# A change to a kernel

A Trainium2 kernel in raw Bass. Each change is traced through the code before it is run; then its result is given, and at the end why.

## The inputs

From the reference program:

~~~python
D_MODEL = 1024
BATCH = 1
SEQ = 256
DEPTH = 2
MIX_WIDTH = D_MODEL
HEAD_DIM = 64
ATTN_WIDTH = D_MODEL // 2
N_Q_HEADS = ATTN_WIDTH // HEAD_DIM
N_KV_HEADS = N_Q_HEADS // 4
KV_WIDTH = N_KV_HEADS * HEAD_DIM
WINDOW = 128
BLOCK = 128
ROPE_THETA = 500000.0
ROPE_DIM = HEAD_DIM // 4
CONV_WIDTH = D_MODEL // 4
CONV_K = 3
POOL_WIDTH = D_MODEL // 4
POOL_WINDOWS = (2, 4, 8, 16)
POOL_GROUP = POOL_WIDTH // len(POOL_WINDOWS)
IN_WIDTH = ATTN_WIDTH + 2 * KV_WIDTH + 3 * CONV_WIDTH + POOL_WIDTH
IN_SPLITS = (ATTN_WIDTH,
             ATTN_WIDTH + KV_WIDTH,
             ATTN_WIDTH + 2 * KV_WIDTH,
             ATTN_WIDTH + 2 * KV_WIDTH + CONV_WIDTH,
             ATTN_WIDTH + 2 * KV_WIDTH + 2 * CONV_WIDTH,
             ATTN_WIDTH + 2 * KV_WIDTH + 3 * CONV_WIDTH)
PEER_HEADS = 8
PEER_NKEYS = 128
PEER_EXPERTS = PEER_NKEYS * PEER_NKEYS
PEER_QDIM = 256
PEER_TOPK = 16
PEER_CHUNK = 128
EPS = 1e-6
MASK_VALUE = -1e30
N_A_LAYERS = DEPTH // 2
D_FF = 2816
def setup_inputs(seed=0):
    out = dict(first_inputs(seed))
    for name, value in second_inputs(seed + 1).items():
        if name != "x":
            out[name + "_2"] = value
    return out
def setup_inputs(seed=0):
    import zlib
    import numpy as np
    out = dict(_drawn_inputs(seed))
    spreads = {}
    factors = {'norm1_g': 2.974,
     'norm2_g': 22.135,
     'q_norm_g': 8.0,
     'k_norm_g': 8.0,
     'attn_sink': 8.0,
     'rg_b_a_2': 64.0,
     'rg_b_x_2': 53.217,
     'pool_scale': 3.328,
     'ffn1_pre_g_2': 7.647,
     'ffn1_post_g_2': 8.0,
     'mix_pre_g_2': 4.591,
     'mix_post_g_2': 5.218,
     'ffn2_pre_g_2': 7.686,
     'ffn2_post_g_2': 8.0,
     'rg_conv_b_2': 2.679,
     'kv_norm_g_2': 6.375}
    for name, (base, spread) in spreads.items():
        noise = np.random.default_rng([zlib.crc32(name.encode()), seed]).standard_normal(out[name].shape)
        drawn = base * np.exp(spread * noise) if base else spread * noise
        out[name] = __import__('jax').numpy.asarray(drawn.astype(out[name].dtype))
    for name, factor in factors.items():
        out[name] = (out[name] * factor).astype(out[name].dtype)
    return out
~~~

## The kernel

This version passes the check below. Parts that the changes do not touch are left out, as marked.

~~~python
from contextlib import ExitStack
import numpy as np
import concourse.bass as bass
from concourse import mybir
ALU = mybir.AluOpType
ACT = mybir.ActivationFunctionType
F32 = mybir.dt.float32
F32R = mybir.dt.float32r
I32 = mybir.dt.int32
U32 = mybir.dt.uint32
AX_X = mybir.AxisListType.X
P = 128
SEQ = 256
D = 1024
KC = D // P
# ... lines 16 to 19 left out
LEAST = -3.0e38
HEAD = 64
# ... lines 22 to 24 left out
ROPE = HEAD // 4
# ... lines 26 to 31 left out
EXPERT_HEADS = 8
KEYS = 128
EXPERTS = KEYS * KEYS
TOPK = 16
UNITS = TILES * EXPERT_HEADS
U_SLOTS = 8
V_SLOTS = 16
GRP = 8
D_FF = 2816
FF_CHUNKS = D_FF // P
D_RNN = 1344
RC = 112
R_CHUNKS = D_RNN // RC
# ... lines 45 to 48 left out
SLOTS = 4
SLOT = 4096
N = 512
def program(nc, A, out):
    with ExitStack() as ctx:
        def sb(name, shape, dt=F32):
            return ctx.enter_context(nc.sbuf_tensor(name, shape, dt))
        def sem(name):
            return ctx.enter_context(nc.semaphore(name))
# ... lines 58 to 62 left out
        junk = h_ext[:, TILES * D:]
        gain_pre = sb("gain_pre", [P, D])
        gain_post = sb("gain_post", [P, D])
        ident = sb("ident", [P, P])
# ... lines 67 to 71 left out
        iota16 = sb("iota16", [P, TOPK])
# ... lines 73 to 88 left out
        keys_raw = sb("keys_raw", [P, 2, KEYS])
        keysT = sb("keysT", [P, 2, KEYS])
        sink = sb("sink", [P, Q_HEADS])
        ada_bias = sb("ada_bias", [8, 2, 384])
        expert_base = sb("expert_base", [P, 1])
# ... lines 94 to 105 left out
        best = sb("best", [P, 2, TOPK])
        best_i = sb("best_i", [P, 2, TOPK], U32)
        best_f = sb("best_f", [P, 2, TOPK])
        place = sb("place", [P, TOPK], U32)
        place2 = sb("place2", [P, 2, TOPK], U32)
        place_f = sb("place_f", [P, 2, TOPK])
        chosen = sb("chosen", [P, 2, TOPK])
        expert_f = sb("expert_f", [P, TOPK])
        expert = sb("expert", [P, 2, TOPK], U32)
        top = sb("top", [P, 2, TOPK])
        neg_top = sb("neg_top", [P, 2, 1])
        gate_e = sb("gate_e", [P, 2, TOPK])
# ... lines 118 to 123 stand in the diff
        rnn_cols = sb("rnn_cols", [RC, 8, R_CHUNKS])
        decay = sb("decay", [RC, 6, R_CHUNKS])
        decay_neg = sb("decay_neg", [RC, R_CHUNKS])
        decay_pos = sb("decay_pos", [RC, R_CHUNKS])
        wf = sb("wf", [P, KC, HEADS2])
        bf = sb("bf", [1, HEADS2])
# ... lines 130 to 135 left out
        AT_ARENA = AT_HT + KC * SEQ
        def overlay(name, at, shape, dt=F32):
            with ExitStack() as scope:
                if at:
                    scope.enter_context(nc.sbuf_tensor("below_" + name, [P, at], F32))
# ... lines 141 to 146 left out
        class Carve:
            def __init__(self, start=0):
                self.at = start
            def __call__(self, size, pattern=None, **kw):
                part = arena[:, self.at:self.at + size]
                self.at += size
                assert self.at <= ARENA, self.at
# ... lines 154 to 157 left out
        shared = c1.at
# ... lines 159 to 174 left out
        qk_sq = h_ext[:, ROPE_N:ROPE_N + TILES * QK * HEAD].rearrange("p (t h d) -> p t h d", t=TILES, h=QK)
        rope_t = h_ext[:, 0:4 * TILES * QK * ROPE // 2].rearrange("p (n t h d) -> p n t h d", n=4, t=TILES, h=QK)
        scores = h_ext[:, 0:2 * GROUP * SEQ].rearrange("p (b i t) -> p b i t", b=2, i=GROUP)
        c2 = Carve(shared)
        qpT = c2(4 * SEQ, "p (b c t) -> p b c t", b=2, c=2)
        half_s = c2(2 * KEYS, "p (h k) -> p h k", h=2)
# ... lines 181 to 187 stand in the diff
        key_s = arena[:, 0:UNITS * 2 * KEYS].rearrange("p (n h k) -> p n h k", n=UNITS, h=2)
        v_ring = ring[:, :, :].rearrange("p s (b d) -> p (s b) d", d=D)
        ADA_N = 384
        ADA_TURNS = 6 * D // (SLOTS * ADA_N)
        BLK = 256
        ROWS = KC * BLK // D
        ada_hi = [overlay(f"ada_hi{u}", AT_ARENA + ARENA - (SLOTS - (u + 1) % SLOTS) * KC * ADA_N, [P, KC * ADA_N], F32R) for u in range(SLOTS)]
        IN_HI = ARENA - SLOTS * KC * BLK
        in_hi = [overlay(f"in_hi{u}", AT_ARENA + IN_HI + u * KC * BLK, [P, KC * BLK], F32R) for u in range(SLOTS)]
        U_AT = c2.at - U_SLOTS * D
        u_opened_by = [EXPERT_HEADS - SLOTS + max(0, (U_AT + (k + 1) * D - 1 - IN_HI) // (KC * BLK)) for k in range(U_SLOTS)]
# ... lines 199 to 214 left out
        rec_at = c3.at
# ... lines 216 to 252 left out
        slot_free = [sem(f"slot_free{i}") for i in range(SLOTS)]
# ... lines 254 to 281 left out
        key_s_ready = sem("key_s_ready")
        expert_ready = sem("expert_ready")
        top_ready, gate_ready = sem("top_ready"), sem("gate_ready")
        u_in = [sem(f"u_in{i}") for i in range(U_SLOTS)]
        u_free = sem("u_free")
        v_in = [sem(f"v_in{i}") for i in range(V_SLOTS)]
# ... lines 288 to 293 stand in the diff
        hT_split = sem("hT_split")
        w_hi_ready, w_split = sem("w_hi_ready"), sem("w_split")
        gu_done, silu_ready, ff_ready = sem("gu_done"), sem("silu_ready"), sem("ff_ready")
        rnn_rows_in, rnn_turned, rnn_cols_ready = sem("rnn_rows_in"), sem("rnn_turned"), sem("rnn_cols_ready")
        rnn_zeroed, rnn_w_in = sem("rnn_zeroed"), sem("rnn_w_in")
        lam_abs, lam_exp, decay_ready = sem("lam_abs"), sem("lam_exp"), sem("decay_ready")
# ... lines 300 to 309 left out
        act_steps, dve_steps, pool_steps = sem("act_steps"), sem("dve_steps"), sem("pool_steps")
        def fan(eng, s):
            eng.drain().then_inc(s, 1)
        class Count:
            def __init__(self):
                self.value = 0
            def next(self):
                self.value += 1
                return self.value
            def reset(self):
                value, self.value = self.value, 0
                assert value
                return value
        FF_NAMES = [("ffn1", 0), ("ffn2", 0), ("ffn1", 1), ("ffn2", 1)]
        first = {}
        at = 0
# ... lines 326 to 341 left out
        def _(sp):
            sp.dma_start(c_rows[:], A["c"].rearrange("o (k p) -> (o k) p", p=P)).then_inc(c_loaded, 16)
            sp.dma_start(pos_i[:], A["positions"].rearrange("o (t p) -> (o t) p", p=P)).then_inc(pos_loaded, 16)
            def load(n, parts, given=slot_in):
                sp.wait_ge(slot_free[n % SLOTS], 1)
                sp.sem_inc(slot_free[n % SLOTS], -1)
                for off, rows, k, m, src in parts:
                    sp.dma_start(ring[0:rows, n % SLOTS, off:off + k * m].rearrange("p (k m) -> p k m", k=k), src).then_inc(given[n % SLOTS], 16)
            with sp.Fori(0, DEPTH) as l:
# ... lines 351 to 355 left out
                def load_gain(name, gain, given, free):
                    sp.wait_ge(free, 1)
                    sp.sem_inc(free, -1)
                    sp.dma_start(gain[:], A[name][bass.ds(l, 1)].to_broadcast([P, D])).then_inc(given, 16)
# ... lines 360 to 362 left out
                sp.dma_start(mix_rows[0:6, :], A["conv_w"][bass.ds(l, 1)].rearrange("o k (c p) -> (o k c) p", p=P)).then_inc(pe_params, 16)
                sp.dma_start(mix_rows[6:8, :], A["pool_scale"][bass.ds(l, 1)].rearrange("o (c p) -> (o c) p", p=P)).then_inc(pe_params, 16)
                sp.dma_start(keys_raw[:], A["peer_keys"][bass.ds(l, 1)].rearrange("o s k d -> k (o s) d")).then_inc(pe_params, 16)
# ... lines 366 to 368 left out
                for part in range(2):
                    sp.dma_start(ada_bias[4 * part:4 * part + 4],
                                 A["b_ada"][bass.ds(l, 1)].rearrange("o (h i u n) -> h (o u) i n", h=2, u=4, n=ADA_N)[part]).then_inc(bias_in, 16)
# ... lines 372 to 378 left out
                sp.dma_start(qk_gain[:, 0:Q_HEADS, :], A["q_norm_g"][bass.ds(l, 1)].unsqueeze(1).to_broadcast([P, Q_HEADS, HEAD])).then_inc(dve_params, 16)
                sp.dma_start(qk_gain[:, Q_HEADS:QK, :], A["k_norm_g"][bass.ds(l, 1)].unsqueeze(1).to_broadcast([P, KV_HEADS, HEAD])).then_inc(dve_params, 16)
                sp.dma_start(sink[:], A["attn_sink"][bass.ds(l, 1)].to_broadcast([P, Q_HEADS])).then_inc(dve_params, 16)
# ... lines 382 to 390 left out
            def gain(name, layer, pre):
# ... lines 392 to 394 left out
                sp.dma_start((gain_pre if pre else gain_post)[:], src.to_broadcast([P, D])).then_inc(pre_in if pre else post_in, 16)
# ... lines 396 to 419 left out
            for u in range(R_CHUNKS):
                at = (u + R_CHUNKS // 2) % R_CHUNKS * 2 * RC
# ... lines 422 to 448 left out
        def _(pool):
# ... lines 450 to 500 left out
            with pool.Fori(0, DEPTH) as l:
# ... lines 502 to 526 left out
                for n, w in enumerate(WINDOWS):
                    left, right = (1, 0) if w == 2 else (w // 4, w // 4)
# ... lines 529 to 600 left out
        def _(act):
# ... lines 602 to 641 left out
            def high(n, hi, width, dmas=1):
# ... lines 643 to 645 left out
                a.activation(hi[slot][:, 0:width], ring[:, slot, 0:width], ACT.Copy).then_inc(w_hi_ready, 1)
            def bank(j):
                return WORK + j % 4
            def softmax_exps(n_units, S, sinks):
                units = attention_units(not sinks)
                a.activation(table_use[:], eps[:], ACT.Exp).then_inc(act_steps, 1)
                act.wait_ge(act_steps, steps.next())
                for u in range(n_units):
# ... lines 654 to 659 left out
                    for i in range(GROUP):
                        ins = a.activation(S[:, b, i, 0:keys], S[:, b, i, 0:keys], ACT.Exp, bias=neg_max[:, b, i:i + 1],
                                           accum_out=row_sum[:, u % 4, i:i + 1])
# ... lines 663 to 665 left out
                    for half in range(2):
                        act.wait_ge(p_turned, 1)
                        act.sem_inc(p_turned, -1)
                        a.activation(turned[:, 4 * half:4 * half + 4, :], ps[:, half, :].rearrange("p (i t) -> p i t", t=P),
                                     ACT.Copy).then_inc(pT_ready, 1)
# ... lines 671 to 675 left out
            with act.Fori(0, DEPTH) as l:
# ... lines 677 to 683 left out
                def mod_block(i, u):
                    act.wait_ge(job_done, 1)
                    act.sem_inc(job_done, -1)
                    act.sem_inc(slot_free[u], 1)
                    a.activation(mod.rearrange("p s d -> p (s d)")[:, bass.ds(i * (4 * ADA_N) + u * ADA_N, ADA_N)], ps[:, bank(u), 0:ADA_N],
                                 ACT.Copy).then_inc(job_taken, 1)
# ... lines 690 to 706 left out
                act.sem_inc(act_steps, -steps.reset())
                fan(act, mod_ready)
                job = 0
                for b in range(8):
                    for t in range(2):
                        act.wait_ge(job_done, 1)
                        act.sem_inc(job_done, -1)
                        if t == 1:
                            act.sem_inc(slot_free[b % SLOTS], 1)
# ... lines 716 to 724 left out
                        a.activation(dst, src, ACT.Copy).then_inc(job_taken, 1)
# ... lines 726 to 730 left out
                    if b == 3:
                        act.wait_ge(head_sq_ready, 1)
                        act.sem_inc(head_sq_ready, -1)
                        a.activation(head_rms[:], head_sq[:], ACT.Sqrt, bias=eps[:], scale=1.0 / HEAD).then_inc(head_rms_ready, 1)
                fan(act, zc_ready)
                for t in range(TILES):
                    act.wait_ge(qk_turned, 1)
                    act.sem_inc(qk_turned, -1)
                    for s in range(KV_HEADS):
                        rows = slice(HEAD * s, HEAD * s + HEAD)
                        a.activation(qTz[rows, GROUP * s:GROUP * s + GROUP, t * P:(t + 1) * P],
                                     ps[rows, WORK + t, :].rearrange("p (c t) -> p c t", t=P), ACT.Copy, scale=HEAD ** -0.5)
                act.wait_ge(qk_turned, 1)
                act.sem_inc(qk_turned, -1)
                a.activation(kT, ps[:, WORK + 2, 0:SEQ], ACT.Copy).then_inc(qkT_ready, 1)
# ... lines 746 to 748 left out
                for cc in range(2):
                    a.activation(mixT[:, 6 + cc, :], ps[:, WORK + 2, cc * SEQ:(cc + 1) * SEQ], ACT.Copy, scale=mix_cols[:, 6 + cc:7 + cc])
                for t in range(TILES):
                    act.wait_ge(attn_turned, 1)
                    act.sem_inc(attn_turned, -1)
                    a.activation(mixT[:, 0:4, t * P:(t + 1) * P], ps[:, WORK + t, :].rearrange("p (c t) -> p c t", t=P),
                                 ACT.Copy).then_inc(mixT_ready, 1)
                a.activation(table_use[:], eps[:], ACT.Sqrt).then_inc(act_steps, 1)
                act.wait_ge(act_steps, steps.next())
                norm_x_tile(0)
                high(0, in_hi, KC * BLK)
                high(1, in_hi, KC * BLK)
                norm_x_tile(1)
                act.sem_inc(act_steps, -steps.reset())
                evacuate_hT(hT_hi)
                def key_products(head):
                    act.wait_ge(job_done, 1)
                    act.sem_inc(job_done, -1)
# ... lines 767 to 773 stand in the diff
                        act.sem_inc(job_done, -1)
                        if c == 1 and head < EXPERT_HEADS - SLOTS:
                            act.sem_inc(slot_free[head % SLOTS], 1)
                        if c == 1 and head >= EXPERT_HEADS - SLOTS:
                            act.sem_inc(experts_open, 1)
                        ins = a.activation(qpT[:, head % 2, c, :], ps[:, bank(query_job(head, c)), 0:SEQ], ACT.Copy)
                        ins.then_inc(job_taken, 1)
                    fan(act, queries_ready)
                    if head + 2 < EXPERT_HEADS:
                        high(head + 2, in_hi, KC * BLK)
# ... lines 784 to 809 stand in the diff
                high(n, w_hi_slots, KC * BLK)
            def high_rnn(n):
                slot = n % SLOTS
                act.wait_ge(slot_in[slot], 16)
                act.sem_inc(slot_in[slot], -16)
                rows, width = (P, RNN_IN) if n < first["rnn_out"] else (RC, D)
                a.activation(rnn_hi[0:rows, slot, 0:width], ring[0:rows, slot, 0:width], ACT.Copy).then_inc(w_hi_ready, 1)
            def feed_forward(f, ahead):
# ... lines 818 to 828 left out
                with act.Fori(0, (FF_CHUNKS - 2) // SLOTS) as i:
# ... lines 830 to 842 left out
            a.activation(rnn_cols[:].rearrange("p k c -> p (k c)"), ps[0:RC, 0, 0:8 * R_CHUNKS], ACT.Copy).then_inc(rnn_cols_ready, 1)
            act.wait_ge(lam_abs, 1)
            act.sem_inc(lam_abs, -1)
            a.activation(decay[:, 1, :], decay[:, 0, :], ACT.Exp, scale=-1.0).then_inc(lam_exp, 1)
            job = 0
            def evacuate(j, dst, function, gate_half=False):
# ... lines 849 to 852 left out
                if j % 2 == 1:
                    act.sem_inc(slot_free[block % SLOTS], 1)
# ... lines 855 to 862 left out
            def gates(s):
# ... lines 864 to 871 left out
                act.wait_ge(act_steps, steps.next())
                for j in range(3 * s, 3 * s + 3):
                    ins = a.activation(decay_a[:, j, :], gate_r[:, j, :], ACT.Exp, scale=decay_neg[:, j:j + 1])
                ins.then_inc(act_steps, 1)
                act.wait_ge(act_steps, steps.next())
# ... lines 877 to 904 left out
            act.wait_ge(act_steps, steps.next())
# ... lines 906 to 915 left out
            act.sem_inc(act_steps, -steps.reset())
# ... lines 917 to 922 left out
            a.activation(f_tok[:], ps[:, bank(0), 0:TILES * HEADS2], ACT.Copy).then_inc(f_ready, 1)
# ... lines 924 to 926 left out
            a.activation(logs[:, 1, :], logs[:, 0, :], ACT.Exp, scale=-1.0).then_inc(f_exp, 1)
# ... lines 928 to 945 left out
            a.activation(c_pad[:, :, 0:HEADS2], ps[:, 0, 0:TILES * HEADS2].rearrange("p (t h) -> p t h", t=TILES), ACT.Copy,
                         scale=-1.0).then_inc(c_ready, 1)
# ... lines 948 to 956 left out
            for j in range(8):
# ... lines 958 to 961 left out
                for s in range(2):
                    rows, head = slice(HEAD * s, HEAD * s + HEAD), 2 * j + s
# ... lines 964 to 977 left out
        def _(pe):
# ... lines 979 to 1200 left out
            def feed_forward(f):
# ... lines 1202 to 1234 left out
                before = down_parts(n, FF_CHUNKS % 2)
# ... lines 1236 to 1370 left out
        def _(dve):
# ... lines 1372 to 1398 left out
            half = ROPE // 2
# ... lines 1400 to 1434 left out
            def low(n, hi, width):
                slot = n % SLOTS
                dve.wait_ge(w_hi_ready, 1)
                dve.sem_inc(w_hi_ready, -1)
                v.tensor_tensor(ring_lo[:, slot, 0:width], ring[:, slot, 0:width], hi[slot][:, 0:width].bitcast(F32),
                                ALU.subtract).then_inc(w_split, 1)
# ... lines 1441 to 1476 left out
            def softmax_rows(second):
                units = attention_units(second)
                S = scores2 if second else scores
                def rows(u):
# ... lines 1481 to 1497 left out
                    v.tensor_reduce(row_max[:, b, :], S[:, b, :, 0:n], AX_X, ALU.max).then_inc(dve_steps, 1)
# ... lines 1499 to 1506 left out
                def close(u):
# ... lines 1508 to 1511 left out
                    if not second:
                        v.tensor_tensor(row_sum[:, u % 4, :], row_sum[:, u % 4, :], sink_e[:, u % 4, :], ALU.add).then_inc(dve_steps, 1)
                        dve.wait_ge(dve_steps, steps.next())
                    v.reciprocal(row_inv[:, b, :], row_sum[:, u % 4, :]).then_inc(dve_steps, 1)
# ... lines 1516 to 1519 left out
                    v.tensor_tensor(dst.rearrange("p (i d) -> p i d", d=HEAD),
                                    ps[:, 2 + b, 0:GROUP * HEAD].rearrange("p (i d) -> p i d", d=HEAD),
                                    row_inv[:, b, :].unsqueeze(2).to_broadcast([P, GROUP, HEAD]), ALU.mult).then_inc(attn_done, 1)
# ... lines 1523 to 1528 left out
                dve.sem_inc(dve_steps, -steps.reset())
            with dve.Fori(0, DEPTH) as l:
                v.tensor_scalar(expert_base[:], expert_base[:], float(EXPERTS), None, ALU.add).then_inc(dve_steps, 1)
# ... lines 1532 to 1541 left out
                v.scalar_tensor_tensor(mod[:, 1, :], mod[:, 1, :], 1.0, gain_pre[:], ALU.add, ALU.mult).then_inc(dve_steps, 1)
                dve.wait_ge(dve_steps, steps.next())
                dve.sem_inc(pre_free, 1)
                for t in range(TILES):
# ... lines 1546 to 1549 left out
                    v.tensor_tensor(h[:, t, :], h[:, t, :], mod[:, 0, :], ALU.add).then_inc(h_ready, 1)
# ... lines 1551 to 1561 left out
                v.scalar_tensor_tensor(mod[:, 4, :], mod[:, 4, :], 1.0, gain_post[:], ALU.add, ALU.mult).then_inc(dve_steps, 1)
# ... lines 1563 to 1567 left out
                v.reciprocal(window_share[:], window_count[:]).then_inc(share_ready, 1)
# ... lines 1569 to 1576 left out
                v.tensor_reduce(head_sq[:], qk_sq[:], AX_X, ALU.add).then_inc(head_sq_ready, 1)
# ... lines 1578 to 1580 left out
                v.reciprocal(head_rms[:], head_rms[:]).then_inc(dve_steps, 1)
                dve.wait_ge(dve_steps, steps.next())
                v.tensor_tensor(qk[:], qk[:], head_rms[:].unsqueeze(3).to_broadcast([P, TILES, QK, HEAD]), ALU.mult).then_inc(dve_steps, 1)
# ... lines 1584 to 1590 left out
                first_half, second_half = qk[:, :, :, 0:half], qk[:, :, :, half:ROPE]
                cos = cosine[:].unsqueeze(2).to_broadcast([P, TILES, QK, half])
                sin = sine[:].unsqueeze(2).to_broadcast([P, TILES, QK, half])
# ... lines 1594 to 1598 left out
                v.tensor_tensor(second_half, rope_t[:, 2], rope_t[:, 3], ALU.add).then_inc(qk_done, 1)
                softmax_rows(False)
                for t in range(TILES):
                    dve.wait_ge(rows_done, 1)
                    dve.sem_inc(rows_done, -1)
                    if t == TILES - 1:
                        dve.sem_inc(slot_free[SLOTS - 1], 1)
# ... lines 1606 to 1722 stand in the diff
                dve.wait_ge(y_ready, 1)
                dve.sem_inc(y_ready, -1)
                for one in slot_free[SLOTS // 2:]:
                    dve.sem_inc(one, 1)
                add_gated(1, 5)
                fan(dve, acc_read)
                dve.sem_inc(dve_steps, -steps.reset())
            def low_ff(n):
                low(n, w_hi_slots, FF_SLOT)
            def low_block(n):
                low(n, w_hi_slots, KC * BLK)
            def feed_forward(f, ahead, give=x_ready):
                n0 = first[f"ff{f}"]
                def gated(b):
# ... lines 1737 to 1749 left out
                with dve.Fori(0, (FF_CHUNKS - 2) // SLOTS) as i:
                    for u in range(SLOTS):
                        gated(u % 2)
                        low_ff(n0 + 2 + u)
                    dve.sem_inc(dve_steps, -steps.reset())
                for u in range(2):
                    gated(u)
                    if ahead is not None:
                        ahead(n0 + FF_CHUNKS + u)
                dve.sem_inc(dve_steps, -steps.reset())
                add_normed(0.5, give)
            def log1p_series(t, total):
                v.tensor_scalar(t[2], t[1], 2.0, None, ALU.add).then_inc(dve_steps, 1)
                dve.wait_ge(dve_steps, steps.next())
                v.reciprocal(t[2], t[2]).then_inc(dve_steps, 1)
# ... lines 1765 to 1771 left out
                for n in range(total - 1, 0, -1):
                    v.scalar_tensor_tensor(t[5], t[5], 1.0 / (2 * n + 1), t[4], ALU.add, ALU.mult).then_inc(dve_steps, 1)
                    dve.wait_ge(dve_steps, steps.next())
                v.scalar_tensor_tensor(t[5], t[5], 1.0, t[3], ALU.add, ALU.mult).then_inc(dve_steps, 1)
# ... lines 1776 to 1806 left out
            v.tensor_tensor(decay[:, 0, :], decay[:, 0, :], decay[:, 5, :], ALU.add).then_inc(dve_steps, 1)
# ... lines 1808 to 1825 left out
            def squares(s):
# ... lines 1827 to 1833 left out
                v.scalar_tensor_tensor(gate_r[:, c], rec[:, c], 1.0, gate_r[:, c], ALU.add, ALU.mult).then_inc(root_in, 1)
# ... lines 1835 to 1942 left out
~~~

## The check

Each version is built for the chip and then run in the instruction-level simulator with its race detector on. The run must end, and the outputs must be finite and agree with the reference within bounds. A version can fail by a data race, a semaphore race, a deadlock, NaN or inf, wrong values, a read of memory that it has not written, or a refusal by the build. The simulator fills memory that was never written with NaN and refuses most reads of bytes that still belong to an earlier tile.

## Change 1, to the kernel above

~~~diff
--- before.py
+++ after.py
@@ -118,6 +118,7 @@
         gate_sum = sb("gate_sum", [P, 2, 1])
         gate_inv = sb("gate_inv", [P, 1])
         gate = sb("gate", [P, TOPK])
+        mixing = sb("mixing", [P, 2, GRP])
         dots = sb("dots", [P, 2, GRP])
         acts = sb("acts", [P, 2, GRP])
         rnn_rows = sb("rnn_rows", [8 * R_CHUNKS, RC])
@@ -181,7 +182,7 @@
         half_r = c2(2 * KEYS, "p (h k) -> p h k", h=2)
         cand = c2(TOPK * TOPK)
         cand_r = c2(TOPK * TOPK)
-        onehot = c2(TOPK * TOPK, "p (k j) -> p k j", k=TOPK)
+        onehot = c2(2 * TOPK * TOPK, "p (s k j) -> p s k j", s=2, k=TOPK)
         AT_QUERY_LO = c2.at
         diag = c2(2 * GRP * P, "p (s t) -> p s t", t=P)
         u_ring = c2(U_SLOTS * D, "p (s d) -> p s d", s=U_SLOTS)
@@ -288,6 +289,7 @@
         v_free = sem("v_free")
         queries_ready, experts_open = sem("queries_ready"), sem("experts_open")
         dots_ready, acts_ready = sem("dots_ready"), sem("acts_ready")
+        half_ready, mixing_ready = sem("half_ready"), sem("mixing_ready")
         diag_ready, diag_free = sem("diag_ready"), sem("diag_free")
         y_ready, acc_read = sem("y_ready"), sem("acc_read")
         ff0_over, ff2_over = sem("ff0_over"), sem("ff2_over")
@@ -767,7 +769,8 @@
                     a.activation(key_s.rearrange("p (t n) h k -> p t n (h k)", t=TILES)[:, :, head, :],
                                  ps[:, bank(key_job(head)), :].rearrange("p (t k) -> p t k", t=TILES),
                                  ACT.Copy).then_inc(job_taken, 1)
-                    fan(act, key_s_ready)
+                    if head < 2:
+                        fan(act, key_s_ready)
                 for head in range(EXPERT_HEADS):
                     for c in range(2):
                         act.wait_ge(job_done, 1)
@@ -784,26 +787,51 @@
                     if head >= 1:
                         key_products(head - 1)
                 key_products(EXPERT_HEADS - 1)
-                act.sem_inc(key_s_ready, 1)
+                fan(act, act_steps)
+                act.wait_ge(act_steps, steps.next())
+                act.sem_inc(act_steps, -steps.reset())
                 def gate_exp(p):
                     act.wait_ge(top_ready, 1)
                     act.sem_inc(top_ready, -1)
                     a.activation(gate_e[:, p, :], top[:, p, :], ACT.Exp, bias=neg_top[:, p, :], accum_out=gate_sum[:, p, :]).then_inc(gate_ready, 1)
+                def next_scores(n):
+                    a.activation(half_s[:].rearrange("p h k -> p (h k)"), key_s[:, bass.ds(n, 1), :, :].rearrange("p n h k -> p (n h k)"),
+                                 ACT.Copy).then_inc(half_ready, 1)
                 def gelu(half):
                     act.wait_ge(dots_ready, 1)
                     act.sem_inc(dots_ready, -1)
                     a.activation(acts[:, half, :], dots[:, half, :], ACT.Gelu).then_inc(acts_ready, 1)
+                def diagonals(half):
+                    act.wait_ge(mixing_ready, 1)
+                    act.sem_inc(mixing_ready, -1)
+                    act.wait_ge(diag_free, 1)
+                    act.sem_inc(diag_free, -1)
+                    for j in range(GRP):
+                        a.activation(diag[:, half * GRP + j, :], ident[:], ACT.Copy, scale=mixing[:, half, j:j + 1]).then_inc(diag_ready, 1)
                 gate_exp(0)
-                with act.Fori(0, UNITS // 2 - 1) as n2:
-                    for p in range(2):
+                gate_exp(1)
+                next_scores(2)
+                gelu(0)
+                diagonals(0)
+                gate_exp(0)
+                next_scores(3)
+                gelu(1)
+                with act.Fori(0, (UNITS - 4) // 2) as n2:
+                    for q in range(2):
+                        diagonals(1)
                         gelu(0)
-                        gate_exp(1 - p)
+                        diagonals(0)
+                        gate_exp(1 - q)
+                        next_scores(n2 * 2 + (4 + q))
                         gelu(1)
-                gelu(0)
-                gate_exp(1)
-                gelu(1)
-                gelu(0)
-                gelu(1)
+                for n in range(UNITS - 3, UNITS):
+                    diagonals(1)
+                    gelu(0)
+                    diagonals(0)
+                    if n + 2 < UNITS:
+                        gate_exp(n % 2)
+                    gelu(1)
+                diagonals(1)
             def high_ff(n):
                 high(n, w_hi_slots, FF_SLOT, 3)
             def high_block(n):
@@ -1606,117 +1634,218 @@
                     add_gated(t, 2)
                     normalise_tile(t, mod[:, 4, :], mod[:, 3, :])
                     low(t, in_hi, KC * BLK)
-                def best_keys(s):
+                def keys_high(s):
                     v.max(best[:, s, 0:8], half_s[:, s, :]).then_inc(dve_steps, 1)
-                    dve.wait_ge(dve_steps, steps.next())
+                    return steps.next()
+                def keys_left(s, after):
+                    dve.wait_ge(dve_steps, after)
+                    v.match_replace(half_r[:, s, :], best[:, s, 0:8], half_s[:, s, :], LEAST).then_inc(dve_steps, 1)
+                    return steps.next()
+                def keys_low(s, after):
+                    dve.wait_ge(dve_steps, after)
+                    v.max(best[:, s, 8:16], half_r[:, s, :]).then_inc(dve_steps, 1)
+                    return steps.next()
+                def keys_high_at(s, after):
+                    dve.wait_ge(dve_steps, after)
                     v.max_index(best_i[:, s, 0:8], best[:, s, 0:8], half_s[:, s, :]).then_inc(dve_steps, 1)
-                    dve.wait_ge(dve_steps, steps.next())
-                    v.match_replace(half_r[:, s, :], best[:, s, 0:8], half_s[:, s, :], LEAST).then_inc(dve_steps, 1)
-                    dve.wait_ge(dve_steps, steps.next())
-                    v.max(best[:, s, 8:16], half_r[:, s, :]).then_inc(dve_steps, 1)
-                    dve.wait_ge(dve_steps, steps.next())
+                    return steps.next()
+                def keys_low_at(s, after):
+                    dve.wait_ge(dve_steps, after)
                     v.max_index(best_i[:, s, 8:16], best[:, s, 8:16], half_r[:, s, :]).then_inc(dve_steps, 1)
-                    dve.wait_ge(dve_steps, steps.next())
-                def best_pairs(p):
+                    return steps.next()
+                def pair_sums(after):
+                    dve.wait_ge(dve_steps, after)
                     v.tensor_tensor(cand[:].rearrange("p (i j) -> p i j", i=TOPK), best[:, 0, :].unsqueeze(2).to_broadcast([P, TOPK, TOPK]),
                                     best[:, 1, :].unsqueeze(1).to_broadcast([P, TOPK, TOPK]), ALU.add).then_inc(dve_steps, 1)
+                    return steps.next()
+                def pairs_high(p, after):
+                    dve.wait_ge(dve_steps, after)
+                    v.max(top[:, p, 0:8], cand[:]).then_inc(dve_steps, 1)
+                    return steps.next()
+                def pairs_left(p, after):
+                    dve.wait_ge(dve_steps, after)
+                    v.match_replace(cand_r[:], top[:, p, 0:8], cand[:], LEAST).then_inc(dve_steps, 1)
+                    return steps.next()
+                def pairs_low(p, after):
+                    dve.wait_ge(dve_steps, after)
+                    v.max(top[:, p, 8:16], cand_r[:]).then_inc(dve_steps, 1)
+                    return steps.next()
+                def close_top(p, after):
+                    dve.wait_ge(dve_steps, after)
+                    v.tensor_scalar(neg_top[:, p, :], top[:, p, 0:1], -1.0, None, ALU.mult).then_inc(top_ready, 1)
+                def pairs_at(p):
+                    v.max_index(place[:, 0:8], top[:, p, 0:8], cand[:]).then_inc(dve_steps, 1)
+                    steps.next()
+                    v.max_index(place[:, 8:16], top[:, p, 8:16], cand_r[:]).then_inc(dve_steps, 1)
+                    return steps.next()
+                def places(after):
+                    dve.wait_ge(dve_steps, after)
+                    v.tensor_scalar(place2[:, 0, :], place[:], 4, None, ALU.logical_shift_right).then_inc(dve_steps, 1)
+                    steps.next()
+                    v.tensor_scalar(place2[:, 1, :], place[:], TOPK - 1, None, ALU.bitwise_and).then_inc(dve_steps, 1)
+                    return steps.next()
+                def floats(after):
+                    v.tensor_copy(best_f[:], best_i[:]).then_inc(dve_steps, 1)
+                    steps.next()
+                    dve.wait_ge(dve_steps, after)
+                    v.tensor_copy(place_f[:], place2[:]).then_inc(dve_steps, 1)
+                    return steps.next()
+                def marks(after):
+                    dve.wait_ge(dve_steps, after)
+                    v.tensor_tensor(onehot.rearrange("p s k j -> p (s k) j"),
+                                    place_f[:].rearrange("p s k -> p (s k)").unsqueeze(2).to_broadcast([P, 2 * TOPK, TOPK]),
+                                    iota16[:].unsqueeze(1).to_broadcast([P, 2 * TOPK, TOPK]), ALU.is_equal).then_inc(dve_steps, 1)
+                    return steps.next()
+                def marked(after):
+                    dve.wait_ge(dve_steps, after)
+                    v.tensor_tensor(onehot, onehot, best_f[:].unsqueeze(2).to_broadcast([P, 2, TOPK, TOPK]), ALU.mult).then_inc(dve_steps, 1)
+                    return steps.next()
+                def choices(after):
+                    dve.wait_ge(dve_steps, after)
+                    v.tensor_reduce(chosen[:].rearrange("p s k -> p (s k)"), onehot.rearrange("p s k j -> p (s k) j"), AX_X, ALU.add).then_inc(dve_steps, 1)
+                    return steps.next()
+                def numbers(after):
+                    dve.wait_ge(dve_steps, after)
+                    v.scalar_tensor_tensor(expert_f[:], chosen[:, 0, :], float(KEYS), chosen[:, 1, :], ALU.mult, ALU.add).then_inc(dve_steps, 1)
+                    return steps.next()
+                def rows_known(p, after):
+                    dve.wait_ge(dve_steps, after)
+                    v.tensor_scalar(expert[:, p, :], expert_f[:], expert_base[:], None, ALU.add).then_inc(expert_ready, 1)
+                def scores_here(n):
+                    dve.wait_ge(key_s_ready, 1)
+                    dve.sem_inc(key_s_ready, -1)
+                    v.tensor_copy(half_s[:].rearrange("p h k -> p (h k)"), key_s[:, n, :, :].rearrange("p h k -> p (h k)")).then_inc(dve_steps, 1)
                     dve.wait_ge(dve_steps, steps.next())
-                    v.max(top[:, p, 0:8], cand[:]).then_inc(dve_steps, 1)
-                    dve.wait_ge(dve_steps, steps.next())
-                    v.max_index(place[:, 0:8], top[:, p, 0:8], cand[:]).then_inc(dve_steps, 1)
-                    dve.wait_ge(dve_steps, steps.next())
-                    v.match_replace(cand_r[:], top[:, p, 0:8], cand[:], LEAST).then_inc(dve_steps, 1)
-                    dve.wait_ge(dve_steps, steps.next())
-                    v.max(top[:, p, 8:16], cand_r[:]).then_inc(dve_steps, 1)
-                    dve.wait_ge(dve_steps, steps.next())
-                    v.max_index(place[:, 8:16], top[:, p, 8:16], cand_r[:]).then_inc(dve_steps, 1)
-                    dve.wait_ge(dve_steps, steps.next())
-                    v.tensor_scalar(neg_top[:, p, :], top[:, p, 0:1], -1.0, None, ALU.mult).then_inc(top_ready, 1)
-                    v.tensor_scalar(place2[:, 0, :], place[:], 4, None, ALU.logical_shift_right).then_inc(dve_steps, 1)
-                    dve.wait_ge(dve_steps, steps.next())
-                    v.tensor_scalar(place2[:, 1, :], place[:], TOPK - 1, None, ALU.bitwise_and).then_inc(dve_steps, 1)
-                    dve.wait_ge(dve_steps, steps.next())
-                    v.tensor_copy(place_f[:], place2[:]).then_inc(dve_steps, 1)
-                    dve.wait_ge(dve_steps, steps.next())
-                    v.tensor_copy(best_f[:], best_i[:]).then_inc(dve_steps, 1)
-                    dve.wait_ge(dve_steps, steps.next())
-                    for s in range(2):
-                        v.tensor_tensor(onehot[:], place_f[:, s, :].unsqueeze(2).to_broadcast([P, TOPK, TOPK]),
-                                        iota16[:].unsqueeze(1).to_broadcast([P, TOPK, TOPK]), ALU.is_equal).then_inc(dve_steps, 1)
-                        dve.wait_ge(dve_steps, steps.next())
-                        v.tensor_tensor(onehot[:], onehot[:], best_f[:, s, :].unsqueeze(1).to_broadcast([P, TOPK, TOPK]), ALU.mult).then_inc(dve_steps, 1)
-                        dve.wait_ge(dve_steps, steps.next())
-                        v.tensor_reduce(chosen[:, s, :], onehot[:], AX_X, ALU.add).then_inc(dve_steps, 1)
-                        dve.wait_ge(dve_steps, steps.next())
-                    v.scalar_tensor_tensor(expert_f[:], chosen[:, 0, :], float(KEYS), chosen[:, 1, :], ALU.mult, ALU.add).then_inc(dve_steps, 1)
-                    dve.wait_ge(dve_steps, steps.next())
-                    v.tensor_scalar(expert[:, p, :], expert_f[:], expert_base[:], None, ALU.add).then_inc(expert_ready, 1)
-                def route(n, p):
-                    v.tensor_copy(half_s[:].rearrange("p h k -> p (h k)"), key_s[:, bass.ds(n, 1), :, :].rearrange("p n h k -> p (n h k)")).then_inc(dve_steps, 1)
-                    dve.wait_ge(dve_steps, steps.next())
-                    for s in range(2):
-                        best_keys(s)
-                    best_pairs(p)
                 split_hT(query_lo)
                 for u in range(2, 4):
                     low(u, in_hi, KC * BLK)
-                dve.wait_ge(key_s_ready, 1)
-                dve.sem_inc(key_s_ready, -1)
-                v.tensor_copy(half_s[:].rearrange("p h k -> p (h k)"), key_s[:, 0, :, :].rearrange("p h k -> p (h k)")).then_inc(dve_steps, 1)
-                dve.wait_ge(dve_steps, steps.next())
+                scores_here(0)
+                high = [keys_high(s) for s in range(2)]
+                left = [keys_left(s, high[s]) for s in range(2)]
+                low(4, in_hi, KC * BLK)
+                more = [keys_low(s, left[s]) for s in range(2)]
+                at = pair_sums(more[1])
                 for s in range(2):
-                    best_keys(s)
-                    low(4 + s, in_hi, KC * BLK)
-                best_pairs(0)
+                    keys_high_at(s, high[s])
+                at = pairs_high(0, at)
+                low(5, in_hi, KC * BLK)
+                at = pairs_left(0, at)
+                for s in range(2):
+                    keys_low_at(s, more[s])
+                close_top(0, pairs_low(0, at))
+                at = places(pairs_at(0))
+                at = marks(floats(at))
+                rows_known(0, numbers(choices(marked(at))))
                 for u in range(6, 8):
                     low(u, in_hi, KC * BLK)
+                scores_here(1)
+                high = [keys_high(s) for s in range(2)]
+                left = [keys_left(s, high[s]) for s in range(2)]
+                more = [keys_low(s, left[s]) for s in range(2)]
+                at = pair_sums(more[1])
+                for s in range(2):
+                    keys_high_at(s, high[s])
+                at = pairs_left(1, pairs_high(1, at))
+                for s in range(2):
+                    keys_low_at(s, more[s])
+                close_top(1, pairs_low(1, at))
                 dve.sem_inc(dve_steps, -steps.reset())
-                def unit(t, n, p, follow):
-                    for g in range(2):
-                        for j in range(GRP):
-                            dve.wait_ge(u_in[j], (l * (2 * UNITS) + (n * 2 + (g + 1))) * 16)
-                            v.tensor_tensor_reduce(out=junk, in0=u_ring[:, j, :], in1=h[:, t, :], scale=1.0, scalar=0.0,
-                                                   op0=ALU.mult, op1=ALU.add, accum_out=dots[:, g, j:j + 1]).then_inc(dve_steps, 1)
-                            dve.wait_ge(dve_steps, steps.next())
-                            dve.sem_inc(u_free, 1)
-                        dve.sem_inc(dots_ready, 1)
-                        if g == 0:
-                            dve.wait_ge(gate_ready, 1)
-                            dve.sem_inc(gate_ready, -1)
-                            v.reciprocal(gate_inv[:], gate_sum[:, p, :]).then_inc(dve_steps, 1)
-                            dve.wait_ge(dve_steps, steps.next())
-                            v.tensor_scalar(gate[:], gate_e[:, p, :], gate_inv[:], None, ALU.mult).then_inc(dve_steps, 1)
-                            dve.wait_ge(dve_steps, steps.next())
-                        dve.wait_ge(acts_ready, 1)
-                        dve.sem_inc(acts_ready, -1)
-                        if g == 0:
-                            dve.wait_ge(diag_free, 1)
-                            dve.sem_inc(diag_free, -1)
-                        for j in range(GRP):
-                            k = g * GRP + j
-                            v.tensor_scalar(diag[:, k, :], ident[:], acts[:, g, j:j + 1], gate[:, k:k + 1], ALU.mult, ALU.mult).then_inc(diag_ready, 1)
-                        if g == 0:
-                            dve.wait_ge(diag_free, 1)
-                            dve.sem_inc(diag_free, -1)
-                            if t == 0:
-                                dve.wait_ge(key_s_ready, 1)
-                                dve.sem_inc(key_s_ready, -1)
-                            if follow:
-                                route(n + 1, 1 - p)
+                def dot(t, n, g, j):
+                    dve.wait_ge(u_in[j], (l * (2 * UNITS) + (n * 2 + (g + 1))) * 16)
+                    v.tensor_tensor_reduce(out=u_ring[:, j, :], in0=u_ring[:, j, :], in1=h[:, t, :], scale=1.0, scalar=0.0,
+                                           op0=ALU.mult, op1=ALU.add, accum_out=dots[:, g, j:j + 1]).then_inc(u_free, 1)
+                def weigh(g):
+                    dve.wait_ge(acts_ready, 1)
+                    dve.sem_inc(acts_ready, -1)
+                    v.tensor_tensor(mixing[:, g, :], acts[:, g, :], gate[:, g * GRP:(g + 1) * GRP], ALU.mult).then_inc(mixing_ready, 1)
+                def unit(t, n, p, before=True, follow=2):
+                    dot(t, n, 0, 0)
+                    if follow >= 1:
+                        at = pairs_at(1 - p)
+                    dot(t, n, 0, 1)
+                    if follow >= 1:
+                        at = places(at)
+                    dot(t, n, 0, 2)
+                    if before:
+                        weigh(1)
+                    if follow >= 1:
+                        at = floats(at)
+                    dve.wait_ge(gate_ready, 1)
+                    dve.sem_inc(gate_ready, -1)
+                    v.reciprocal(gate_inv[:], gate_sum[:, p, :]).then_inc(dve_steps, 1)
+                    inverted = steps.next()
+                    dot(t, n, 0, 3)
+                    dve.wait_ge(dve_steps, inverted)
+                    v.tensor_scalar(gate[:], gate_e[:, p, :], gate_inv[:], None, ALU.mult).then_inc(dve_steps, 1)
+                    gated = steps.next()
+                    if follow >= 1:
+                        at = marks(at)
+                    dot(t, n, 0, 4)
+                    if follow >= 1:
+                        at = marked(at)
+                    dot(t, n, 0, 5)
+                    if follow >= 1:
+                        at = choices(at)
+                    dot(t, n, 0, 6)
+                    if follow >= 1:
+                        at = numbers(at)
+                    dot(t, n, 0, 7)
+                    fan(dve, dots_ready)
+                    if follow >= 1:
+                        rows_known(1 - p, at)
+                    dot(t, n, 1, 0)
+                    if follow == 2:
+                        dve.wait_ge(half_ready, 1)
+                        dve.sem_inc(half_ready, -1)
+                        high = [keys_high(s) for s in range(2)]
+                    dot(t, n, 1, 1)
+                    if follow == 2:
+                        left = [keys_left(s, high[s]) for s in range(2)]
+                    dot(t, n, 1, 2)
+                    dve.wait_ge(dve_steps, gated)
+                    weigh(0)
+                    if follow == 2:
+                        more = [keys_low(s, left[s]) for s in range(2)]
+                    dot(t, n, 1, 3)
+                    if follow == 2:
+                        at = pair_sums(more[1])
+                        keys_high_at(0, high[0])
+                    dot(t, n, 1, 4)
+                    if follow == 2:
+                        at = pairs_high(p, at)
+                        keys_high_at(1, high[1])
+                    dot(t, n, 1, 5)
+                    if follow == 2:
+                        at = pairs_left(p, at)
+                        keys_low_at(0, more[0])
+                    dot(t, n, 1, 6)
+                    if follow == 2:
+                        at = pairs_low(p, at)
+                        keys_low_at(1, more[1])
+                    dot(t, n, 1, 7)
+                    fan(dve, dots_ready)
+                    if follow == 2:
+                        close_top(p, at)
+                    dve.wait_ge(dve_steps, steps.value)
                     dve.sem_inc(dve_steps, -steps.reset())
-                with dve.Fori(0, EXPERT_HEADS // 2) as i:
-                    for p in range(2):
-                        unit(0, i * 2 + p, p, True)
+                unit(0, 0, 0, before=False)
+                with dve.Fori(0, EXPERT_HEADS // 2 - 1) as i:
+                    for q in range(2):
+                        unit(0, i * 2 + (1 + q), 1 - q)
+                unit(0, EXPERT_HEADS - 1, 1)
                 dve.sem_inc(params_free, 1)
-                with dve.Fori(0, EXPERT_HEADS // 2 - 1) as i:
-                    for p in range(2):
-                        unit(1, i * 2 + (EXPERT_HEADS + p), p, True)
+                unit(1, EXPERT_HEADS, 0)
+                with dve.Fori(0, EXPERT_HEADS // 2 - 2) as i:
+                    for q in range(2):
+                        unit(1, i * 2 + (EXPERT_HEADS + 1 + q), 1 - q)
                 dve.wait_ge(y_ready, 1)
                 dve.sem_inc(y_ready, -1)
                 add_gated(0, 5)
                 dve.sem_inc(dve_steps, -steps.reset())
-                unit(1, UNITS - 2, 0, True)
-                unit(1, UNITS - 1, 1, False)
+                unit(1, UNITS - 3, 1)
+                unit(1, UNITS - 2, 0, follow=1)
+                unit(1, UNITS - 1, 1, follow=0)
+                weigh(1)
                 dve.wait_ge(diag_free, 1)
                 for one in slot_free[:SLOTS // 2]:
                     dve.sem_inc(one, 1)
~~~

### Trace

1. Hunks in order.
 - New SBUF `mixing` [P,2,8], 64 bytes per partition.
 - `onehot` doubles to 512 words, so `diag` and `u_ring` move up 256 words.
 - New semaphores `half_ready`, `mixing_ready`.
 - `key_s_ready` is given only for heads 0 and 1, and the final extra increment goes.
 - ACT now copies `key_s` into `half_s`, builds `diag`, and takes `diag_free`.
 - DVE runs the top-k chain two units ahead, writes `dot` products in place in `u_ring`, and writes `mixing` with `weigh`. It keeps one old line at the end, `dve.wait_ge(diag_free, 1)`.

2. Does the arena still hold? `c2` takes 1024+256+256+256+256+512+2048+8192 = 12800 words above `shared`. `shared` and `ARENA` are left out, so the total cannot be formed. The assert in `Carve` means that if it builds, `U_AT` = `c2.at` - 8192 is at most `IN_HI` = `ARENA` - 8192. `diag`'s space then ends no higher than `in_hi` begins, and `u_opened_by` follows `c2.at` by itself.

3. `key_s_ready`: two fans (heads 0, 1) meet two waits (`scores_here(0)` and `scores_here(1)`). From unit 2 on, ACT reads `key_s` itself. Its own writes are closed by `fan(act, act_steps)` and a wait on that drain. The count balances.

4. Who may overwrite `half_s`? `next_scores(2)` follows `gate_exp(1)`, which waits for `close_top(1)`. That instruction waits for the `pairs_low` count, and both `keys_high_at` reads carry smaller counts. Inside `unit`, `keys_high_at(1, ...)` is issued before `pairs_left` and `pairs_low`, so it is covered too. `keys_low_at(1)` comes after `pairs_low` but reads `half_r` only. The DVE reads behind `half_ready`.

5. Loop counts on ACT: unit 0 is written out, the Fori has (16-4)/2 = 6 trips of two (units 1 to 12), then 13, 14, 15. `next_scores` gives 2, 3, then 4..15. The last comes at n2=5, q=1: 10+5 = 15. DVE runs 0; 1..6; 7; 8; 9..12; 13; 14; 15, with `follow=2` for 0..13, thus 14 takes of `half_ready` against 14 gives. `top_ready`: 2+14 = 16 gives, and `gate_exp` runs 2+1+12+1 = 16 times. Parities: unit 9 uses p=1 and unit 13 uses p=1, both odd. All agree.

6. DVE read-after-write inside the chain. The Trainium skill's VectorE page says the DRAIN does not make a same-engine read safe, so each edge needs a wait.
 - `pairs_at` has no wait. Its inputs come from the previous unit, which ends with `dve.wait_ge(dve_steps, steps.value)`. Before unit 0 they are covered by the wait in `close_top`.
 - `tensor_copy(best_f, best_i)` has none either, and the same waits cover it.
 - `weigh(0)` has `dve.wait_ge(dve_steps, gated)`. `weigh(1)` reads a `gate` from the previous unit and is issued before the new `gate`.
 - `marked` broadcasts `best_f` [P,2,1,16] over k. The sum over j gives `chosen[s,k]`, the same number as before. Its three free dimensions are like those of the rope operands.

7. `dots`, `acts`, `mixing` across engines.
 - `dots[:,0]` of unit n+1 is written after `weigh(0)` of n took `acts_ready`. The half-1 dots come after `weigh(1)` at dot 2.
 - `mixing[:,0]` of n+1 waits for `gelu(0)` of n+1, which ACT issues behind `diagonals(0)` of n on its FIFO queue.
 - `fan(dve, dots_ready)` drains the accumulator outputs.
 - `u_free` rides on the in-place instruction, so the gather cannot come before the read or the write.

8. `expert[:, 1-p]` is rewritten in unit n after dot (0,7). The old code had first taken two `diag_free` tokens, which tied this to PE being through unit n-2 or n-1. The V gathers of n-1 read the same row. `u_in` of unit n shows Pool has issued that unit's U gathers. Whether the V gathers of n-1 were issued before them is in lines left out. Open, a possible race.

9. Deadlock? PE's half 1 of unit n-1 now needs `weigh(1)` in unit n, after dot (0,2), which needs three U gathers of n. If Pool issues U before V in a unit, that goes through. Pool's order is left out, so this too stays open.

10. Now `diag_free`, whose waits moved. Old: DVE took two tokens per unit and was the only waiter. With all 32 taken, `dve.wait_ge(diag_free, 1)` at the end could be met only by PE's give for half 0 of unit 15, and that licensed `slot_free[:SLOTS // 2]`. Those are ring slots 0 and 1, 2 x 4096 words, that is V rows 0..7.

11. New: ACT takes them in `diagonals`. The last steps on DVE are `weigh(1)` and then, at once, the plain wait. The last on ACT is `diagonals(1)` of unit 15, which waits for `mixing_ready` from that very `weigh(1)` and then does `act.sem_inc(diag_free, -1)`. The 32nd take is therefore not done when DVE reaches its wait. Its token is PE's give for half 1 of unit 14, whose diagonals were built at the start of unit 15. That token is likely standing.

12. Is there anything between that orders them? DVE took `acts_ready` of `gelu(1)` of unit 15, which lies behind `diagonals(0)` of 15 but before `diagonals(1)`. No line makes DVE wait for ACT's decrement. So the wait for 1 can be met by (14, half 1) or by (15, half 0), and ACT's decrement is unordered with it. PE may still be reading V rows 0..7 when the slots are freed. In time PE has probably finished, but nothing proves it. Net tokens stay positive, so this does not hang.

13. Weighing. The unordered wait and decrement on `diag_free` stands on printed lines and holds on every schedule. The freed ring slots are its data-race consequence, and the `expert` rewrite is a possible race that rests on unseen Pool code. Values would probably stay right in time order. The forecast is a semaphore race at the unchanged `dve.wait_ge(diag_free, 1)`.

Verdict before the run: it fails with a semaphore race (chance of passing: 22 in 100).

### Result

The version failed with a data race.

~~~text
RaceCondition: Single-core race (core 0)
WRITE(weight_ring) without proper synchronization with prior op READ(weight_ring) which is PE instruction #1854, but this WRITE is only synchronized with PE instructions through #1853. The current op is SDMA packets on HWDGE queue of SP (qSPDynamicHW) engines 0,1,2,3,4,5,6,7,8,9,10,11,12,13,14,15 (#50 on engine 0).
Prior Instruction I-5217 :  PE Matmult wait:S[v_in0]>=R[PE_tmp_5214] out=[dt.float32@ps_set+1024:[[4096, 128], [1, 512]]] in=[dt.float32@weight_ring_set:[[16384, 128], [1, 512]], dt.float32@arena_set+10752:[[21824, 128], [1, 128]]] start_tensor_calc=False stop_tensor_calc=False tile_size=(128, 128) tile_position=(0, 0) 
Current Instruction I-65 :  SP DMACopy out=[dt.float32@weight_ring_set:[[16384, 128], [384, 8], [1, 384]], R64[SP_bcreg0_lo:SP_bcreg0_hi]] in=[dt.float32@in_w_ada_set:R[SP_tmp_63][[6144, 128], [786432, 8], [1, 384]], R64[SP_bcreg0_lo:SP_bcreg0_hi]] queue=qSPDynamicHW mode=Copy oob_is_err=True cce_op=AluOpType.bypass single_packet=False ant_dge_precooked=True  update:S[slot_in0]+=16
~~~

## Trying a fix

Steps 11 and 12 found this. PE #1854, waiting for `v_in0`, reads V row 0 for half 0 of unit 15. The SP write that fills `slot_in0` is ordered only through #1853, because DVE's `diag_free` wait lacks an order behind ACT's 32nd take.

~~~diff
--- before.py
+++ after.py
@@ -833,4 +833,5 @@
                     gelu(1)
                 diagonals(1)
+                act.sem_inc(half_ready, 1)
             def high_ff(n):
                 high(n, w_hi_slots, FF_SLOT, 3)
@@ -1847,4 +1848,6 @@
                 unit(1, UNITS - 1, 1, follow=0)
                 weigh(1)
+                dve.wait_ge(half_ready, 1)
+                dve.sem_inc(half_ready, -1)
                 dve.wait_ge(diag_free, 1)
                 for one in slot_free[:SLOTS // 2]:
~~~

ACT gives `half_ready` after its 32nd take, so DVE's wait can be met only by PE's give for half 0 of unit 15. `half_ready` then has 15 gives and 15 takes per layer. ACT needs nothing from DVE after `weigh(1)`, so no circular wait forms, and no memory is added. The remaining risk is a hidden race, such as the `expert` rewrite against left-out Pool lines or an arena handover in the second layer. Passing is more likely than not. Chance of passing: 77 in 100.

The patched version read memory that it had not written, or went out of bounds.

~~~text
RuntimeError: Attempt to read data for sbuf tensor arena (id: 86) accessed memory that's potentially conflicting with
  - ada_hi0 (line 142, 
~~~

### A second try, on top of the first

The first fault no longer shows; this second one lay behind it. The message is cut, but names a read of `arena` over bytes held by `ada_hi0`. The first message gives `arena` rows of 21824 words and `diag` at 10752. `ada_hi0` starts at 21824 - 3 x 3072 = 12608, while `diag` ends at 12800, so entries 14 and 15, both half 1, now lie partly or wholly in it. Freeing ring slot 0 after half 0 of unit 15 lets ACT write layer 1's `ada_hi0` before PE reads them, the likely refused read. The doubled `onehot` set this off: `diag` ended at 12544 before. A repair can recover these 256 words. `half_r` is last read before `marks` writes `onehot`, and is rewritten only after `choices` is waited for, so the two can share space.

~~~diff
--- before.py
+++ after.py
@@ -180,8 +180,8 @@
         qpT = c2(4 * SEQ, "p (b c t) -> p b c t", b=2, c=2)
         half_s = c2(2 * KEYS, "p (h k) -> p h k", h=2)
-        half_r = c2(2 * KEYS, "p (h k) -> p h k", h=2)
         cand = c2(TOPK * TOPK)
         cand_r = c2(TOPK * TOPK)
         onehot = c2(2 * TOPK * TOPK, "p (s k j) -> p s k j", s=2, k=TOPK)
+        half_r = arena[:, c2.at - 2 * KEYS:c2.at].rearrange("p (h k) -> p h k", h=2)
         AT_QUERY_LO = c2.at
         diag = c2(2 * GRP * P, "p (s t) -> p s t", t=P)
~~~

`diag` returns to 10496..12544 and `u_ring` to 12544..20736, clear of `ada_hi0` for `diag` and as in the passing version for both. `onehot` and `half_r` are touched by DVE alone, and existing `dve_steps` waits separate their uses, at the unit's end and through `numbers`. The `half_ready` order stays. What could still fail is a later handover to the feed-forward phase, or the `expert` rewrite against Pool. Those weigh less than the recovered addresses. Chance of passing: 80 in 100.

The patched version passed the check.

The run confirms that both refusals are gone, though the patched version was not run on a chip. The first run tested the `half_ready` order alone. The `half_r` move was run only with it. Together they cure both faults: DVE must now follow ACT's last take, and `diag` ends at 12544, below `ada_hi0`. The early give of `slot_free[:SLOTS // 2]` stays. The cost is that `half_r` and `onehot` can no longer be live together. Both tries rest in part on lines left out: PE's gives of `diag_free`, and the steps that fill `ada_hi0` in the next layer. The second message is cut, so that PE's read of `diag` was the refused one is inferred from the addresses and from the pass.

## Why change 1 failed

A wait for a count proves only the increments that satisfy it, and an unordered decrement elsewhere leaves open which those are. This follows from the code. Before the change DVE did both the takes and the last wait, so its program order protected the gives of `slot_free`.

The second fault has another rule. Names laid over the same words are kept apart by addresses or by an order, and a moved address may need an order that was never there. Before the change `diag` ended below `ada_hi0`, so freeing ring slot 0 after half 0 of unit 15 was harmless to half 1. The `Carve` assert checks only the end of `arena`, not what an `overlay` shares with it.

A chip could be harmed by both faults (not run): the Trainium skill's architecture overview states that engines run in parallel and are ordered only by semaphores. The DMA may overwrite V rows, and ACT may overwrite `diag`, before PE has read them.

The trace in hindsight. Steps 10 to 12 found the right line, token and ring slots. Step 13 put the semaphore race at `dve.wait_ge(diag_free, 1)` first and called the data race its consequence. The run reported the memory pair, which `slot_free[:SLOTS // 2]` directly licenses.

Step 12's remark that "In time PE has probably finished" was unsupported. PE's half 0 matmuls of unit 15 wait for V rows, and nothing in DVE's path has to wait for those matmuls.

Step 2 tested the moved `diag` and `u_ring` against the end of `arena` and against `in_hi`, but not against `ada_hi`, whose line is printed too. That left the second fault unseen. The row length in the first message made its arithmetic possible.

Step 8 left the old tie at "n-2 or n-1". By the trace's token count, 2n+2 takes before `route` reach the give for half 1 of unit n-1. The doubts of steps 8 and 9 concern lines that the patched version leaves alone, and its run reported neither.

To carry over. When a change moves the decrements of a counting semaphore to another engine, recount every plain wait left behind on the old engine: it may be met by a token the new taker has not yet consumed. If that wait releases a buffer, follow the release to the memory accesses and weigh the data race first. When a change also shifts buffers, compare their new ranges with every overlay of the same memory, including those of the next loop trip.
